# A change to a kernel

A Trainium2 kernel in Tile. Each change is traced through the code before it is run; then its result is given, and at the end why.

## The inputs

From the reference program:

~~~python
D_MODEL = 1024
BATCH = 1
SEQ = 512
DEPTH = 1
HEAD_DIM = 64
N_HEADS = D_MODEL // HEAD_DIM
SWA_Q_HEADS = 3 * N_HEADS // 8
NSA_Q_HEADS = SWA_Q_HEADS
FOX_HEADS = N_HEADS - SWA_Q_HEADS - NSA_Q_HEADS
KV_HEADS = 2
GQA_GROUP = SWA_Q_HEADS // KV_HEADS
Q_BLOCK = 128
SWA_WINDOW = 128
CMP_BLOCK = 32
CMP_STRIDE = 16
SEL_BLOCK = 64
SEL_TOP_N = 8
NSA_WINDOW = 512
SEL_Q_CHUNK = 32
SEL_FORCE = 1.0e4
FORGET_BIAS_INIT = 3.0
N_EXPERTS = 32
TOP_K = 4
D_EXPERT = D_MODEL
SWIGLU_LIMIT = 7.0
SWIGLU_ALPHA = 1.702
MOE_BLOCK = 128
LN_EPS = 1e-5
FOX_W = FOX_HEADS * HEAD_DIM
SWA_QW = SWA_Q_HEADS * HEAD_DIM
NSA_QW = NSA_Q_HEADS * HEAD_DIM
KV_W = KV_HEADS * HEAD_DIM
COL_SIZES = (FOX_W, FOX_W, FOX_W, FOX_HEADS,
             SWA_QW, KV_W, KV_W,
             NSA_QW, KV_W, KV_W, KV_W, KV_W, KV_W, KV_W, 3 * NSA_Q_HEADS)
N_IN_COLS = sum(COL_SIZES)
FOX_F_OFFSET = 3 * FOX_W
kernel_name = "hybrid_fox_swa_nsa_moe_deepnorm"
_drawn_inputs = setup_inputs
def setup_inputs(seed: int = 0) -> dict:
    key = jax.random.key(seed)
    ks = jax.random.split(key, 18)
    beta = (8.0 * DEPTH) ** -0.25
    L, D = DEPTH, D_MODEL
    def nrm(k, shape, scale):
        return scale * jax.random.normal(k, shape, jnp.float32)
    x = nrm(ks[0], (BATCH, SEQ, D), 1.0)
    w_in = nrm(ks[1], (L, D, N_IN_COLS), D ** -0.5)
    b_in = nrm(ks[2], (L, N_IN_COLS), 0.01).at[:, FOX_F_OFFSET:FOX_F_OFFSET + FOX_HEADS].add(FORGET_BIAS_INIT)
    sinks = nrm(ks[3], (L, SWA_Q_HEADS), 0.5)
    cmp_pe = nrm(ks[4], (L, 2, CMP_BLOCK, HEAD_DIM), 0.02)
    cmp_w1 = nrm(ks[5], (L, 2, CMP_BLOCK * HEAD_DIM, HEAD_DIM), (CMP_BLOCK * HEAD_DIM) ** -0.5)
    cmp_w2 = nrm(ks[6], (L, 2, HEAD_DIM, HEAD_DIM), HEAD_DIM ** -0.5)
    w_out = nrm(ks[7], (L, D, D), beta * D ** -0.5)
    ln1_g = 1.0 + nrm(ks[8], (L, D), 0.02)
    ln1_b = nrm(ks[9], (L, D), 0.02)
    router_w = nrm(ks[10], (L, D, N_EXPERTS), D ** -0.5)
    router_b = nrm(ks[11], (L, N_EXPERTS), 0.01)
    w_gate_up = nrm(ks[12], (L, N_EXPERTS, D, 2 * D_EXPERT), D ** -0.5)
    b_gate_up = nrm(ks[13], (L, N_EXPERTS, 2 * D_EXPERT), 0.01)
    w_down = nrm(ks[14], (L, N_EXPERTS, D_EXPERT, D), beta * D_EXPERT ** -0.5)
    b_down = nrm(ks[15], (L, N_EXPERTS, D), 0.01)
    ln2_g = 1.0 + nrm(ks[16], (L, D), 0.02)
    ln2_b = nrm(ks[17], (L, D), 0.02)
    return {"x": x, "w_in": w_in, "b_in": b_in, "sinks": sinks,
            "cmp_pe": cmp_pe, "cmp_w1": cmp_w1, "cmp_w2": cmp_w2, "w_out": w_out,
            "ln1_g": ln1_g, "ln1_b": ln1_b, "router_w": router_w, "router_b": router_b,
            "w_gate_up": w_gate_up, "b_gate_up": b_gate_up, "w_down": w_down,
            "b_down": b_down, "ln2_g": ln2_g, "ln2_b": ln2_b}
def setup_inputs(seed=0):
    import zlib
    import numpy as np
    out = dict(_drawn_inputs(seed))
    spreads = {}
    factors = {'sinks': 4.712,
     'cmp_pe': 8.0,
     'router_b': 3.604,
     'b_gate_up': 8.0,
     'b_down': 8.0,
     'ln2_g': 2.858,
     'ln2_b': 2.874}
    for name, (base, spread) in spreads.items():
        noise = np.random.default_rng([zlib.crc32(name.encode()), seed]).standard_normal(out[name].shape)
        drawn = base * np.exp(spread * noise) if base else spread * noise
        out[name] = jnp.asarray(drawn.astype(out[name].dtype))
    for name, factor in factors.items():
        out[name] = (out[name] * factor).astype(out[name].dtype)
    return out
~~~

## The kernel

This version passes the check below. Parts that the changes do not touch are left out, as marked.

~~~python
from contextlib import ExitStack
import concourse.bass as bass
import concourse.tile as tile
from concourse import mybir
from concourse._compat import with_exitstack
FT = mybir.dt.float32
I32 = mybir.dt.int32
BF = mybir.dt.bfloat16
FR = mybir.dt.float32r
U32 = mybir.dt.uint32
AF = mybir.ActivationFunctionType
OP = mybir.AluOpType
AX = mybir.AxisListType
PSUM = bass.MemoryType.PSUM
DRAM = bass.MemoryType.DRAM
P = 128
S = 512
D = 1024
NT = S // P
HD = 64
NC_CMP = 31
NE = 32
TOPK = 4
SL, NG, NQ = 32, 3, 4
CAP = SL * NG
# ... lines 26 to 32 stand in the diff
BIG = 1.0e30
SLOPES = [2.0 ** (-8.0 * i / 12) for i in range(1, 13)]
SWA_SL = SLOPES[0::2]
NSA_SL = SLOPES[1::2]
QSC = HD ** -0.5
C_FQ, C_FK, C_FV, C_FF = 0, 256, 512, 768
C_SQ, C_SK, C_SV = 772, 1156, 1284
C_NQ, C_NKC, C_NVC, C_NKS, C_NVS, C_NKW, C_NVW, C_NG = 1412, 1796, 1924, 2052, 2180, 2308, 2436, 2564
R_FQ, R_FK, R_SQ, R_SK, R_SV, R_NQ, R_NKC, R_NVC, R_NKS, R_NKW = 0, 2, 4, 7, 8, 9, 12, 13, 14, 16
N_ROWS = 18
def dram_ap(ap, offset, dims):
    return bass.AP(tensor=ap.tensor, offset=ap.offset + offset, ap=dims)
@with_exitstack
def layer(ctx, tc, x, w_in, b_in, sinks, cmp_pe, cmp_w1, cmp_w2, w_out, ln1_g, ln1_b,
          router_w, router_b, w_gate_up, b_gate_up, w_down, b_down, ln2_g, ln2_b, out, dbg=None):
# ... lines 48 to 50 left out
    orow = out.rearrange("b s d -> (b s) d")
    consts = ctx.enter_context(tc.tile_pool(name="consts", bufs=1))
    dpool = ctx.enter_context(tc.tile_pool(name="dpool", bufs=1, space=DRAM))
    x1d = dpool.tile([S * NQ, 256], FT, name="x1d")
    accd = dpool.tile([S * NQ, 256], FT, name="accd")
    chunks = []
    order = []
    for e in range(NE + 1):
        if e < NE:
            order += [("gu", e, k) for k in range(8)]
        if e > 0:
            order += [("dn", e - 1, n) for n in range(4)]
    wt = {}
    state = {"next": 0}
    def fetch(pool, pin=False):
        kind, e, k = order[state["next"]]
        t = pool.tile([P, 2, 1024], FT, name="wring", tag="wring")
# ... lines 68 to 72 left out
        if pin:
            tc.keep_in_program_order(ins)
        wt[order[state["next"]]] = t
        state["next"] += 1
    ident = consts.tile([P, P], FT, name="ident")
    slots = []
    def ring_pool(n):
        p = ctx.enter_context(tc.tile_pool(name=f"ring{len(slots)}", bufs=n, side="left", reuse_waits="tile"))
        slots.extend([p] * n)
    def x1_pool():
        p = ctx.enter_context(tc.tile_pool(name="x1p", bufs=1, side="left", reuse_waits="tile"))
        return (p.tile([P, NT, 1024], FT, name="x1all"), p.tile([G, 2048], BF, name="bpart"),
                p.tile([G, NE], BF, name="bsel"))
    def token_pool():
        p = ctx.enter_context(tc.tile_pool(name="xgp", bufs=1, side="left", reuse_waits="tile"))
        return [p.tile([P, 768], FT, name=f"xg{i}") for i in range(3)]
    def prefetch(n=NE, pin=False):
        for _ in range(min(n, len(slots) - state["next"])):
            fetch(slots[state["next"]], pin)
    routing, x1all, bpart, bsel, xgb = attention(tc, locals())
    moe(ctx, tc, locals())
def attention(tc, env):
    nc = tc.nc
    ident, xrow = env["ident"], env["xrow"]
# ... lines 97 to 99 left out
    left, right, heads = ExitStack(), ExitStack(), ExitStack()
    def pool(stack, name, bufs=1, **kw):
        return stack.enter_context(tc.tile_pool(name=name, bufs=bufs, side="right" if stack in (right, heads) else "left",
                                                reuse_waits="tile", **kw))
# ... lines 104 to 108 left out
    psum = right.enter_context(tc.tile_pool(name="psum", bufs=2, space=PSUM))
    late = ExitStack()
    mix_n = late.enter_context(tc.tile_pool(name="mix_n", bufs=1, side="right", reuse_waits="tile"))
    wp = late.enter_context(tc.tile_pool(name="wp", bufs=3, side="right", reuse_waits="tile"))
    nsa = ExitStack()
    hpool = nsa.enter_context(tc.tile_pool(name="heads", bufs=1, side="right", reuse_waits="tile"))
    nsap = nsa.enter_context(tc.tile_pool(name="nsap", bufs=1, side="right", reuse_waits="tile"))
    proj = ExitStack()
    xp = proj.enter_context(tc.tile_pool(name="xp", bufs=1, side="left"))
    cmp_ = ExitStack()
    cp = cmp_.enter_context(tc.tile_pool(name="cmp", bufs=1, side="left"))
# ... lines 120 to 122 left out
    nc.vector.tensor_scalar(ident, dist[:, S - P:], 0.0, None, op0=OP.is_equal)
    routing = Routing(tc, env["consts"], dist)
    nc.scalar.preload_act_table_set("natural_log_exp_and_others")
    xr = [cp.tile([P, D], FT, name="xr", tag="c4", bufs=6) for _ in range(NT)]
    def load_x(t):
        for h in range(2 if t == 0 else 1):
            cs = slice(h * 512, (h + 1) * 512) if t == 0 else slice(0, D)
            nc.sync.dma_start(xr[t][:, cs], xrow[t * P:(t + 1) * P, cs])
    def load_piece(segs, k0=0, k1=8):
        n = sum(m for _, m in segs)
# ... lines 133 to 139 left out
    def split_piece(piece, eng=nc.gpsimd, pin=False):
# ... lines 141 to 144 left out
        ins = nc.scalar.copy(h[:, :m], raw[:, :m])
        if pin:
            tc.keep_in_program_order(ins)
        eng.tensor_tensor(l[:, :m], raw[:, :m], h[:, :m].bitcast(FT), op=OP.subtract)
# ... lines 149 to 158 left out
    nc.vector.tensor_scalar(tri, dist[:, S - P:], 0.0, BIG, op0=OP.is_lt, op1=OP.mult)
# ... lines 160 to 172 left out
    nc.vector.tensor_scalar(bcm, bc, 0.0, BIG, op0=OP.is_lt, op1=OP.mult)
# ... lines 174 to 176 left out
    for h in range(6):
        nc.vector.tensor_scalar(bcs[:, :, h, :], bc, NSA_SL[h], None, op0=OP.mult)
# ... lines 179 to 183 left out
    for t in range(NT):
        for a in range(2):
            pt = psum.tile([P, S], FT, name="xTp", tag="pj" if a else "pt")
            for k in range(4):
                nc.tensor.transpose(pt[:, k * P:(k + 1) * P], xr[t][:, (4 * a + k) * P:(4 * a + k + 1) * P], ident)
            v = pt.rearrange("p (k q) -> p k q", k=4)
            dst = (slice(None), slice(4 * a, 4 * a + 4), slice(t * P, (t + 1) * P))
            nc.scalar.copy(xh[dst], v)
            nc.vector.tensor_tensor(xl[dst], v, xh[dst].bitcast(FT), op=OP.subtract)
# ... lines 193 to 195 left out
    nc.tensor.transpose(bps[:, :N_ROWS], brow, ident[:N_ROWS, :N_ROWS])
# ... lines 197 to 200 left out
    def proj_t(c0, row):
# ... lines 202 to 206 left out
        for q in ((0, 256), (256, S)) if row == R_NKC else ((0, S),):
            qs = slice(*q)
            for k in range(8):
                for n_, (a, b) in enumerate(((wh, xh), (wh, xl), (wl, xh))):
# ... lines 211 to 213 left out
        nc.scalar.activation(t, ps, AF.Identity, bias=bscl[:, row:row + 1], scale=scl[:, row:row + 1])
        return t
    HALF = [slice(0, HD), slice(HD, P)]
    def query_pair(c0, row, dst0, dst1, eng=nc.vector):
        t = proj_t(c0, row)
        for h, d in enumerate((dst0, dst1)):
            a, b = HALF[h], HALF[1 - h]
            nc.scalar.copy(d[a, :], t[a, :])
            eng.tensor_tensor(d[b, :], t[a, :], d[a, :].bitcast(FT), op=OP.subtract)
    def key_pair(c0, row, dst0, dst1, eng=nc.vector):
        t = proj_t(c0, row)
        for h, (dh, dl) in enumerate((dst0, dst1)):
            a, b = HALF[h], HALF[1 - h]
            nc.scalar.copy(dh[a, :], t[a, :])
            eng.tensor_tensor(dl[a, :], t[a, :], dh[a, :].bitcast(FT), op=OP.subtract)
            nc.scalar.copy(dh[b, :], t[a, :])
            nc.vector.tensor_copy(dl[b, :], dl[a, :].bitcast(FT))
    def proj_v(segs, dst, bias):
        n = sum(m for _, m in segs)
        halves = [split_piece(load_piece(segs, 4 * a, 4 * a + 4)) for a in range(2)]
        for t in range(NT):
            ps = psum.tile([P, S], FT, name="pjv", tag="pj")
            for k in range(8):
                wh, wl = halves[k // 4]
                ts = slice(t * P, (t + 1) * P)
                for n_, (a, b) in enumerate(((xh, wh), (xh, wl), (xl, wh))):
                    nc.tensor.matmul(ps[:, :n], a[:, k, ts], b[:, k % 4, :], start=(k == 0 and n_ == 0),
                                     stop=(k == 7 and n_ == 2))
            nc.vector.tensor_add(dst[:, t, :], ps[:, :n], bias)
    def bias_rows(segs, name):
        n = sum(m for _, m in segs)
# ... lines 245 to 252 left out
    for u, (c0, row) in enumerate(((C_NKC, R_NKC), (C_NVC, R_NVC))):
# ... lines 254 to 256 left out
        w1c.append(w1t)
        x2 = cp.tile([P, 2, S], FT, name="x2", tag="c4", bufs=6)
        nc.vector.tensor_copy(x2[:HD, 0, :], k32[:HD, :])
        nc.scalar.copy(x2[HD:, 0, :S - 1], k32[:HD, 1:])
        nc.vector.tensor_copy(x2[:HD, 1, :], k32[HD:, :])
        nc.scalar.copy(x2[HD:, 1, :S - 1], k32[HD:, 1:])
        xs.append(x2)
# ... lines 264 to 275 left out
    for u in range(2):
        nc.tensor.transpose(pp[:, u * 16:(u + 1) * 16], pe_r[:, u], ident[:16, :16])
# ... lines 278 to 280 left out
    for u in range(2):
        blk = cp.tile([P, 16, 2, NC_CMP], FT, name="blk", tag="c4", bufs=6)
        for h in range(2):
            src = xs[u][:, h]
            wnd = bass.AP(tensor=src.tensor, offset=src.offset, ap=[list(src.ap[0]), [2, 16], [16, NC_CMP]])
            (nc.gpsimd if h else nc.vector).tensor_tensor(blk[:, :, h, :], wnd,
                                                          peT[:, u, :, None].to_broadcast([P, 16, NC_CMP]), op=OP.add)
# ... lines 288 to 296 left out
    nc.scalar.activation(x3, x3, AF.Exp, scale=-2.0 * 0.7978845608028654)
# ... lines 298 to 310 left out
    for h in range(6):
        r = slice(32 * (h % 4), 32 * (h % 4 + 1))
        vp = psum.tile([P, S], FT, name="vp", tag="sc", bufs=3)
# ... lines 314 to 329 left out
    for a, m in ((0, 4), (1, 2)):
        cs = psum.tile([P, S], FT, name="cs", tag="sc", bufs=3)
# ... lines 332 to 337 left out
    for i0 in (0, 2):
        pt = psum.tile([P, 2, 192], FT, name="cpt", tag="pt")
# ... lines 340 to 351 left out
    nc.scalar.activation(cma, cma, AF.Exp, scale=-1.0)
# ... lines 353 to 360 left out
    for i in range(NT):
        pt = psum.tile([P, S], FT, name="pt", tag="pt")
# ... lines 363 to 375 left out
    def soft(ps, n, bias, slope, init, nm, den, pr=None):
# ... lines 377 to 381 left out
    def probs_t(pr, n, r, pool=False, more=None):
# ... lines 383 to 386 left out
        pt = psum.tile([P, S], FT, name="pt", tag="pt")
# ... lines 388 to 440 left out
    mix_fs = late.enter_context(tc.tile_pool(name="mix_fs", bufs=1, side="right", reuse_waits="tile"))
    hpool = pool(heads, "heads")
    fox = ExitStack()
    fp = fox.enter_context(tc.tile_pool(name="fox", bufs=1, side="left", reuse_waits="tile"))
# ... lines 445 to 450 left out
    nc.scalar.activation(z, z, AF.Exp, scale=-1.0)
    nc.scalar.activation(z, z, AF.Ln, bias=1.0)
# ... lines 453 to 471 left out
    part = fp.tile([P, S], BF, name="cpart")
    dec = fp.tile([P, S], BF, name="dec")
    nc.vector.tensor_copy(part, cr)
    nc.gpsimd.tensor_tensor(cr, cr, part, op=OP.subtract)
    nc.vector.tensor_scalar(dec, part, sel[:, 0:1], None, op0=OP.mult)
    for j in (1, 2):
        part = fp.tile([P, S], BF, name="cpart")
# ... lines 479 to 512 left out
    sp = swa.enter_context(tc.tile_pool(name="swa", bufs=1, side="right", reuse_waits="tile"))
# ... lines 514 to 520 left out
    nc.vector.tensor_scalar(bs, bd, float(P), BIG, op0=OP.is_ge, op1=OP.mult)
# ... lines 522 to 527 left out
    pt = psum.tile([P, S], FT, name="pt", tag="pt")
# ... lines 529 to 536 left out
    x1all, bpart, bsel = env["x1_pool"]()
    env["ring_pool"](NA[0])
    outq = []
    def load_out(q):
        cs = slice(q * 256, (q + 1) * 256)
# ... lines 542 to 584 left out
    nc.vector.tensor_reduce(sel, ident[:G, :G].rearrange("p (j e) -> p e j", j=3), AX.X, OP.add)
    nc.vector.tensor_copy(bsel, sel)
    for c in range(4):
        cs = slice(c * 512, (c + 1) * 512)
        r = work.tile([P, S], FT, name="bres", tag="q32", bufs=2)
        for j in range(3):
            nc.sync.dma_start(r[j * NE:(j + 1) * NE, :], env["b_gate_up"][0, :, cs])
        nc.scalar.copy(bpart[:, cs], r[:G, :])
        nc.vector.tensor_tensor(r[:G, :], r[:G, :], bpart[:, cs], op=OP.subtract)
        for j in (1, 2):
            nc.scalar.copy(bpart[j * NE:(j + 1) * NE, cs], r[j * NE:(j + 1) * NE, :])
        j = slice(2 * NE, G)
        nc.vector.tensor_tensor(r[j, :], r[j, :], bpart[j, cs], op=OP.subtract)
        nc.scalar.copy(bpart[j, cs], r[j, :])
    swa.close()
    heads.close()
# ... lines 601 to 603 left out
    def fold():
        gps = psum.tile([P, S], FT, name="gps", tag="sc", bufs=3)
        nc.tensor.transpose(gps[:, :16], gbr, ident[:16, :16])
        nc.vector.tensor_copy(gbT, gps[:, :16].rearrange("p (j k) -> p j k", j=2))
        rps = psum.tile([P, S], FT, name="rps", tag="sc", bufs=3)
        for j in range(2):
            for k in range(8):
                nc.tensor.matmul(rps[:, j * NE:(j + 1) * NE], gbT[:, j, k:k + 1].to_broadcast([P, P]), rw[:, k, :],
# ... lines 612 to 614 left out
        nc.vector.tensor_tensor(rw, rw, gbT[:, 0, :, None].to_broadcast([P, 8, NE]), op=OP.mult)
    lp = psum.tile([P, NT, P], FT, name="lp", tag="ot", bufs=1)
    def turn(t, q):
        pt = psum.tile([P, S], FT, name="pt", tag="pt")
        for k in range(2):
            kk = 2 * q + k
            ins = nc.tensor.transpose(pt[:, k * P:(k + 1) * P], x1all[:, t, kk * P:(kk + 1) * P], ident)
            if q == 3:
                tc.keep_in_program_order(ins)
        x1t = work.tile([P, 2, P], FT, name="x1t", tag="x1t", bufs=2)
        nc.scalar.copy(x1t, pt[:, :256].rearrange("p (k q) -> p k q", k=2))
        for k in range(2):
            nc.tensor.matmul(lp[:, t, :NE], x1t[:, k, :], rw[:, 2 * q + k, :], start=(t == q == k == 0),
                             stop=(q == 3 and k == 1), skip_group_check=True)
    def router(t, rs):
        lg = routing.gd[:, t, :]
        nc.vector.scalar_tensor_tensor(lg, rsum, rs[:, 1:2], rb, op0=OP.mult, op1=OP.add)
        nc.vector.scalar_tensor_tensor(lg, lp[:, t, :NE], rs[:, 0:1], lg, op0=OP.mult, op1=OP.add)
        routing.pick(small, t, lg)
    picked = []
    def select(t):
        if t == 0:
            picked.extend(psum.tile([P, 4, CAP], FT, name="sel", tag="sc", bufs=3) for _ in range(2))
        for k in range(8):
            tc.keep_in_program_order(
                nc.tensor.matmul(picked[k // 4][:, k % 4, :], x1all[:, t, k * P:(k + 1) * P], routing.oh0[:, t, :],
                                 start=(t == 0 and k % 4 == 0), stop=(t == NT - 1), skip_group_check=True))
    def first_rows(xt):
        for k in range(8):
            nc.scalar.activation(xt[:, k % 2::2, SL * (k // 2):SL * (k // 2 + 1)],
                                 picked[k // 4][:, k % 4, :].rearrange("p (g s) -> p g s", g=NG), AF.Identity,
                                 scale=gbT[:, 0, k:k + 1], bias=gbT[:, 1, k:k + 1])
    def scaled(t, gb):
        for a in range(2):
            v = x1all[:, t, a * S:(a + 1) * S]
            eng = nc.gpsimd if NORM1[t][a] == "p" else nc.vector
            eng.tensor_tensor(v, v, gb[:, 0, a * S:(a + 1) * S], op=OP.mult)
            eng.tensor_tensor(v, v, gb[:, 1, a * S:(a + 1) * S], op=OP.add)
        nc.scalar.dma_start(env["x1d"].rearrange("(s c) d -> s (c d)", c=NQ)[t * P:(t + 1) * P, :], x1all[:, t, :])
    mix = {5 + c: (mnh, mnl, c) for c in range(3)}
    mix.update({c: (mfh, mfl, c) for c in range(5)})
    st = rsm.tile([P, NT, 4, 6], FT, name="bnst")
    def product(q, t, rows, first, last, ps, parts):
        ts = slice(t * P, (t + 1) * P)
        for r in rows:
            mh, ml, c = mix[r]
            wh, wl = parts[r // 4]
            for n_, (a, b) in enumerate(((mh, wh), (mh, wl), (ml, wh))):
                ins = nc.tensor.matmul(ps, a[:, c, ts], b[:, r % 4, :], start=(first and r == rows[0] and n_ == 0),
                                       stop=(last and r == rows[-1] and n_ == 2), skip_group_check=True)
                if q == 3:
                    tc.keep_in_program_order(ins)
    def residual(q, t, ps):
        cs = slice(q * 256, (q + 1) * 256)
        nc.vector.scalar_tensor_tensor(x1all[:, t, cs], x1all[:, t, cs], ALPHA, ps, op0=OP.mult, op1=OP.add)
        nc.vector.bn_stats(st[:, t, q, :], x1all[:, t, cs])
    def close(t):
        turn(t, 3)
        mv = small.tile([P, 2], FT, name="mv", tag="mv")
        nc.vector.bn_aggr(mv, st[:, t])
        rs = small.tile([P, 2], FT, name="rs", tag="rs")
        nc.scalar.activation(rs[:, 0:1], mv[:, 1:2], AF.Ln, bias=routing.eps)
        nc.scalar.activation(rs[:, 0:1], rs[:, 0:1], AF.Exp, scale=-0.5)
        nc.vector.scalar_tensor_tensor(rs[:, 1:2], mv[:, 0:1], -1.0, rs[:, 0:1], op0=OP.mult, op1=OP.mult)
        router(t, rs)
        for a in range(2):
            v = x1all[:, t, a * S:(a + 1) * S]
            nc.scalar.activation(v, v, AF.Identity, bias=rs[:, 1:2], scale=rs[:, 0:1])
    fold()
    for q in range(4):
        parts = [split_piece(outq.pop(0)) for _ in range(2)]
# ... lines 686 to 689 left out
        if q < 3:
            pss = [psum.tile([P, 2, 256], FT, name="op", tag="pj") for _ in range(2)]
            halves = ([5, 6, 7, 4], [0, 1, 2, 3]) if q == 0 else ([4, 5, 6, 7], [0, 1, 2, 3])
            for n_, rows in enumerate(halves):
# ... lines 694 to 698 left out
        else:
            for t in range(NT):
# ... lines 701 to 703 left out
                if t == NT - 1:
                    late.close()
                    xgb = env["token_pool"]()
                    env["ring_pool"](NA[2])
                    gb = env["slots"][-1].tile([P, 2, D], FT, name="gb", tag="wring")
                    for j, src in enumerate((env["ln1_g"], env["ln1_b"])):
                        nc.sync.dma_start(gb[:, j], dram_ap(src, 0, [[0, P], [1, D]]))
                    env["prefetch"](NA[2] - 1, True)
                if t > 1:
                    routing.place(work, psum, t - 2)
                if t > 0:
                    close(t - 1)
            close(NT - 1)
            select(0)
            routing.place(work, psum, 2)
            select(1)
            routing.place(work, psum, 3)
            select(2)
            select(3)
            first_rows(xgb[0].rearrange("p (a q) -> p a q", a=6))
            routing.gates_of(rsm, work)
            for t in range(NT):
                scaled(t, gb)
    right.close()
    return routing, x1all, bpart, bsel, xgb
class Routing:
    def __init__(self, tc, pool, dist):
# ... lines 731 to 733 left out
        self.msk = pool.tile([P, NT, NE], BF, name="msk")
        self.pos = pool.tile([P, NE, NT], FT, name="pos")
        self.val = pool.tile([P, NE, NT, 5], BF, name="val")
# ... lines 737 to 742 left out
        self.us = pool.tile([P, P], BF, name="us")
        nc.vector.tensor_scalar(self.us, dist[:, S - P:], 0.0, None, op0=OP.is_lt)
        self.mhalf = pool.tile([P, 1], FT, name="mhalf")
        nc.gpsimd.memset(self.mhalf, -0.5)
        self.eps = pool.tile([P, 1], FT, name="eps")
        nc.gpsimd.memset(self.eps, EPS)
        self.on = pool.tile([P, P], BF, name="on")
        nc.gpsimd.memset(self.on, 1.0)
        self.slot = pool.tile([P, NG * P], BF, name="slot")
        nc.gpsimd.iota(self.slot, pattern=[[SL, NG], [0, NQ], [1, SL]], base=0, channel_multiplier=0, **kw)
# ... lines 753 to 758 left out
        nc.vector.tensor_reduce(self.cm, cf[:, 1:4], AX.X, OP.add)
        nc.vector.tensor_scalar(self.cm, self.cm, -float(NQ), None, op0=OP.add)
        self.big = pool.tile([P, 1], FT, name="big")
        nc.vector.tensor_scalar(self.big, pio, float(NQ * S), self.cm, op0=OP.add, op1=OP.subtract)
    def pick(self, small, t, lg):
# ... lines 764 to 769 left out
        nc.vector.tensor_tensor(oh, self.ie[:, :, None].to_broadcast([P, NE, TOPK]),
                                i8[:, None, :TOPK].to_broadcast([P, NE, TOPK]), op=OP.is_equal)
        nc.vector.tensor_reduce(self.msk[:, t, :], oh, AX.X, OP.max)
    def place(self, work, psum, t):
        nc, msk = self.nc, self.msk
# ... lines 775 to 777 left out
        for u in range(t + 1):
            self.tc.keep_in_program_order(
                nc.tensor.matmul(pp[:, :NE], self.us if u == t else self.on, msk[:, u, :], start=(u == 0), stop=(u == t)))
        nc.scalar.copy(self.pos[:, :, t], pp[:, :NE])
        nc.vector.scalar_tensor_tensor(self.oh0[:, t, :].rearrange("p (g s) -> p g s", g=NG),
                                       self.slot.rearrange("p (g c s) -> p g c s", g=NG, c=NQ)[:, :, 0, :],
                                       self.pos[:, 0, t:t + 1], msk[:, t, 0:1][:, :, None].to_broadcast([P, NG, SL]),
                                       op0=OP.is_equal, op1=OP.mult)
        nc.scalar.activation(self.val[:, :, t, 1], msk[:, t, :], AF.Copy, scale=float(512 * t))
    def gates_of(self, pool, work):
        nc, gd = self.nc, self.gd
        gs = pool.tile([P, NT], FT, name="gs")
        nc.vector.tensor_scalar(gs, self.v8[:, :, 0], -1.0, None, op0=OP.mult)
        for t in range(NT):
            nc.scalar.activation(gd[:, t, :], gd[:, t, :], AF.Exp, bias=gs[:, t:t + 1])
        r1 = work.tile([P, NT * NE], FT, name="r1", tag="q32", bufs=2).rearrange("p (t e) -> p t e", t=NT)
        part = [self.val[:, :, :, j].rearrange("p e t -> p t e") for j in (0, 2, 3, 4)]
        nc.vector.tensor_scalar(part[0], self.msk, self.tokp, None, op0=OP.mult)
        nc.vector.tensor_tensor(gd, gd, self.msk, op=OP.mult)
        nc.vector.tensor_reduce(gs, gd, AX.X, OP.add)
        nc.vector.reciprocal(gs, gs)
        nc.vector.tensor_tensor(gd, gd, gs[:, :, None].to_broadcast([P, NT, NE]), op=OP.mult)
        nc.vector.tensor_copy(part[1], gd)
        nc.vector.tensor_tensor(r1, gd, part[1], op=OP.subtract)
        nc.vector.tensor_copy(part[2], r1)
        nc.vector.tensor_tensor(part[3], r1, part[2], op=OP.subtract)
    def places(self, a, pos, pin=False):
        n = pos.shape[1]
        ins = self.nc.vector.tensor_tensor(a, self.slot[:, None, :].to_broadcast([P, n, NG * P]),
                                           pos[:, :, None].to_broadcast([P, n, NG * P]), op=OP.is_equal)
        if pin:
            self.tc.keep_in_program_order(ins)
        return a
    def listed(self, ip, o, a, val):
        for g in range(NG):
# ... lines 813 to 815 left out
    def rows(self, pool, v, n, ix):
        nc = self.nc
        inv = pool.tile([P, n, NG], FT, name="inv", tag="inv")
        nc.vector.tensor_scalar(inv, v[:, :, :, 0], 0.0, self.big, op0=OP.is_equal, op1=OP.mult)
        nc.vector.scalar_tensor_tensor(inv, v[:, :, :, 0], self.cm, inv, op0=OP.add, op1=OP.add)
        nc.vector.tensor_add(ix, inv, v[:, :, :, 1])
    def gates(self, pool, v, n, gw):
        g = pool.tile([P, n, NG], FT, name="gsum", tag="inv")
        self.nc.vector.tensor_add(g, v[:, :, :, 4], v[:, :, :, 3])
        self.nc.vector.tensor_add(gw, g, v[:, :, :, 2])
def moe(ctx, tc, env):
    nc = tc.nc
    ident, routing, x1all = env["ident"], env["routing"], env["x1all"]
    x1d, accd, fetch, order, wt, state = (env[k] for k in ("x1d", "accd", "fetch", "order", "wt", "state"))
    slots, orow, bpart, bsel = env["slots"], env["orow"], env["bpart"], env["bsel"]
    b_gate_up, b_down, xgb = env["b_gate_up"], env["b_down"], env["xgb"]
    rt = ctx.enter_context(tc.tile_pool(name="rt", bufs=1, side="right", reuse_waits="tile"))
    mk = ctx.enter_context(tc.tile_pool(name="mk", bufs=2, side="right", reuse_waits="tile"))
    msm = ctx.enter_context(tc.tile_pool(name="msm", bufs=4, side="right", reuse_waits="tile"))
    psg = ctx.enter_context(tc.tile_pool(name="psg", bufs=1, space=PSUM))
    pst = ctx.enter_context(tc.tile_pool(name="pst", bufs=3, space=PSUM))
    nring = len(slots)
    gups = psg.tile([P, NG, 512], FT, name="gu")
    yaps = psg.tile([P, NQ, 256], FT, name="ya")
    def fetch_next(pin=False):
        if state["next"] < len(order):
            fetch(slots[state["next"] % nring], pin)
    def loads():
        bd = [mk.tile([P, 6, P], FT, name="bd", tag="at").rearrange("p a b -> p (a b)") for _ in range(2)]
        for hf in range(2):
            for t in range(NT):
                tc.keep_in_program_order(nc.sync.dma_start(bd[hf][t * NE:(t + 1) * NE, :512],
                                                           b_down[0, :, hf * 512:(hf + 1) * 512]))
        return bd
    def start_sum(bd):
        gt = rt.tile([P, P], FT, name="gt")
        gp = pst.tile([P, 512], FT, name="gp", tag="tr")
        nc.tensor.transpose(gp[:, :P], routing.gd.rearrange("p t e -> p (t e)"), ident)
        nc.vector.tensor_copy(gt, gp[:, :P])
        for t in range(NT):
            r = slice(t * NE, (t + 1) * NE)
            for hf in range(2):
                sl = slice(hf * 512, (hf + 1) * 512)
                ps = pst.tile([P, 512], FT, name="ip", tag="tr")
                nc.tensor.matmul(ps, gt[r, :], bd[hf][r, :512], start=True, stop=True)
                nc.vector.scalar_tensor_tensor(x1all[:, t, sl], x1all[:, t, sl], ALPHA, ps, op0=OP.mult, op1=OP.add)
            nc.gpsimd.dma_start(accd.rearrange("(s c) d -> s (c d)", c=NQ)[t * P:(t + 1) * P, :], x1all[:, t, :])
    nbi = rt.tile([P, NE + 1], I32, name="nbi")
    thr = rt.tile([P, NE], I32, name="thr")
    def count():
        cnt = rt.tile([P, NE], FT, name="cnt")
        cp = pst.tile([P, 512], FT, name="cp", tag="tr")
        for t in range(NT):
            nc.tensor.matmul(cp[:, :NE], routing.on, routing.msk[:, t, :], start=(t == 0), stop=(t == NT - 1))
        nc.vector.tensor_copy(cnt, cp[:, :NE])
        nbf = rt.tile([P, NE + 1], FT, name="nbf")
        nc.vector.tensor_scalar(nbf[:, :NE], cnt, float(CAP), None, op0=OP.is_gt)
        cge = rt.tile([P, NE], FT, name="cge")
# ... lines 874 to 878 left out
        nc.vector.tensor_scalar(thr, cnt, float(2 * SL), None, op0=OP.is_gt)
    bases = [0, 1] + list(range(2, NE, 2))
    ixs, gwt = {}, {}
    def plan(e0):
        n = next((b for b in bases if b > e0), NE) - e0
        ip = pst.tile([P, 512], FT, name="ixp", tag="tr")
        for e in range(n):
            a = mk.tile([P, NT, NG * P], BF, name="places", tag="places")
            routing.places(a, routing.pos[:, e0 + e], pin=e0 == 1)
            routing.listed(ip, e * 5 * NG, lambda t: a[:, t], routing.val[:, e0 + e])
        v = mk.tile([P, n, NG, 5], FT, name="ixv", tag="ixv")
        nc.vector.tensor_copy(v, ip[:, :n * 5 * NG].rearrange("p (e g v) -> p e g v", g=NG, v=5))
        ix = rt.tile([P, n, NG], I32, name="ix", tag="ix", bufs=3)
        gw = rt.tile([P, n, NG], FT, name="gw", tag="gw", bufs=3)
        routing.rows(msm, v, n, ix)
        routing.gates(msm, v, n, gw)
        for e in range(n):
            ixs[e0 + e] = [ix[:, e, g:g + 1] for g in range(NG)]
            gwt[e0 + e] = [gw[:, e, g:g + 1] for g in range(NG)]
    for i in (1, 2):
        nc.gpsimd.memset(xgb[i], 0.0)
    def gather(ix, i):
        xg = xgb[i % 3]
        for g in range(NG):
            nc.gpsimd.indirect_dma_start(out=xg[:, g * 256:(g + 1) * 256], out_offset=None, in_=x1d,
                                         in_offset=bass.IndirectOffsetOnAxis(ap=ix[g], axis=0),
                                         bounds_check=NQ * S - 1, oob_is_err=False)
        return xg
    def transposed(src, tag, bufs):
        dst = mk.tile([P, 6, P], FT, name=tag, tag=tag, bufs=bufs)
        for a, n in ((0, 4), (4, 2)):
            pt = pst.tile([P, 512], FT, name="tp", tag="tr")
            for u in range(n):
                tc.keep_in_program_order(
                    nc.tensor.transpose(pt[:, u * P:(u + 1) * P], src[:, (a + u) * P:(a + u + 1) * P], ident))
            nc.scalar.copy(dst[:, a:a + n], pt[:, :n * P].rearrange("p (u q) -> p u q", q=P))
        return dst
    def listed(xt, k, g):
        return xt[:, 2 * g + k % 2, SL * (k // 2):SL * (k // 2 + 1)]
# ... lines 918 to 920 left out
    def groups(more, full, part):
        full()
        if more is None:
            part()
        else:
            with tc.If(more > 0):
                part()
    def gate_up(xt, weights, pick, more=None, between={}):
        ps = gups
        def column_tiles(lhs, w, start, stop, gs):
            for g in gs:
                for c in range(NQ):
                    nc.tensor.matmul(ps[SL * c:SL * (c + 1), g, :], lhs(g), w[:, c * 512:(c + 1) * 512], start=start,
                                     stop=stop)
        def rows(w, k, gs):
            if k == 0:
                column_tiles(lambda g: pick.to_broadcast([G, SL]), bpart, True, False, gs)
            column_tiles(lambda g: listed(xt, k, g), w, False, k == 7, gs)
        step = 1 if more is None else 2
        for k0 in range(0, 8, step):
            ws = {}
            def full():
                for k in range(k0, k0 + step):
                    ws[k] = weights(k).rearrange("p a c -> p (a c)")
                    rows(ws[k], k, range(2))
            groups(more, full, lambda: [rows(w, k, range(2, NG)) for k, w in ws.items()])
            between.get(k0 + step - 1, lambda: None)()
        return ps
    def act(ps):
        v = ps.rearrange("p g (f u) -> p g f u", u=2)
        ga = mk.tile([P, 3, 256], FT, name="ga", tag="ga", bufs=1)
        nc.vector.tensor_scalar(ga, v[:, :, :, 0], 7.0, None, op0=OP.min)
        up = mk.tile([P, 3, 256], FT, name="up", tag="up", bufs=1)
        nc.vector.tensor_scalar(up, v[:, :, :, 1], 7.0, -7.0, op0=OP.min, op1=OP.max)
        sg = mk.tile([P, 3, 256], FT, name="sg", tag="sg", bufs=1)
        nc.scalar.activation(sg, ga, AF.Sigmoid, scale=1.702)
# ... lines 957 to 963 stand in the diff
                for g in gs:
                    for c in range(NQ):
                        nc.tensor.matmul(ya[SL * c:SL * (c + 1), g, :], listed(at, k, g),
                                         w[:, k % 2, c * 256:(c + 1) * 256], start=(k == 0 and g % 2 == 0),
                                         stop=(k == 7), skip_group_check=True)
        for k0 in (0, 4):
            ws = {}
            def full():
                for k in (k0, k0 + 2):
# ... lines 973 to 987 stand in the diff
            w = wt.pop((kind, e, k))
            fetch_next()
# ... lines 990 to 995 stand in the diff
        xgs[e] = gather(ixs[e], e)
    start = loads()
    hid = act(gate_up(xgb[0].rearrange("p (a q) -> p a q", a=6), ring("gu", 0), bsel[:, 0:1], None,
                      {3: lambda: begin(1), 5: lambda: plan(0), 6: lambda: (start_sum(start), count()), 7: lambda: (fetch_next(), begin(2))}))
    xt = transposed(xgs.pop(1), "xt", 1)
    more = {}
    for e in range(1, NE + 1):
        if e < NE:
            at = []
            if e + 2 < NE:
# ... lines 1006 to 1020 stand in the diff
    extra = ctx.enter_context(tc.tile_pool(name="more", bufs=2))
    w_gate_up, w_down = env["w_gate_up"], env["w_down"]
    wm = [slots[-1].tile([P, 2, 1024], FT, name=f"wm{k}", tag="wring") for k in range(4)]
    why = "a count of blocks, at most ceil(S / CAP)"
    nmax = -(-S // CAP) - 1
    some = nc.values_load(nbi[0:1, NE:NE + 1], min_val=0, max_val=nmax, skip_runtime_bounds_check_because=why)
    with tc.If(some > 0):
        with tc.For_i(0, NE) as e:
            pick = extra.tile([G, 1], BF, name="pick", bufs=1)
            nc.vector.tensor_copy(pick, bsel[:, bass.ds(e, 1)])
            col = extra.tile([P, NT], FT, name="col", bufs=1)
            cval = extra.tile([P, NT, 5], BF, name="cval", bufs=1)
            nc.vector.tensor_copy(col[:, None, :], routing.pos[:, bass.ds(e, 1), :])
            nc.vector.tensor_copy(cval[:, None], routing.val[:, bass.ds(e, 1), :, :])
            nb = nc.values_load(nbi[0:1, bass.ds(e, 1)], min_val=0, max_val=nmax,
                                skip_runtime_bounds_check_because=why)
            with tc.For_i(0, nb):
                nc.vector.tensor_scalar(col, col, -float(CAP), None, op0=OP.add)
                ip = pst.tile([P, 512], FT, name="ixp", tag="tr")
                a = mk.tile([P, NT, NG * P], BF, name="places", tag="places")
                routing.places(a, col)
                routing.listed(ip, 0, lambda t: a[:, t], cval)
                v = extra.tile([P, 1, NG, 5], FT, name="vm", bufs=1)
                nc.vector.tensor_copy(v, ip[:, :5 * NG].rearrange("p (e g v) -> p e g v", g=NG, v=5))
                ix = extra.tile([P, 1, NG], I32, name="ixm", bufs=1)
                gw = extra.tile([P, 1, NG], FT, name="gwm", bufs=1)
                routing.rows(msm, v, 1, ix)
                routing.gates(msm, v, 1, gw)
                ixg = [ix[:, 0, g:g + 1] for g in range(NG)]
                def stream(src, view):
                    def get(k):
                        t = wm[k % 4]
                        nc.sync.dma_start(t, view(src, k))
                        return t
                    return get
                def gu_view(w, k):
                    return w[0, bass.ds(e, 1), k * P:(k + 1) * P, :].rearrange("o p (a c) -> (o p) a c", a=2)
                def dn_view(w, k):
                    return w[0, bass.ds(e, 1), k * 256:(k + 1) * 256, :].rearrange("o (a p) c -> p (o a) c", p=P)
                xg = gather(ixg, 0)
                hm = act(gate_up(transposed(xg, "xt", 1), stream(w_gate_up, gu_view), pick))
                down(transposed(hm, "at", 2), stream(w_down, dn_view), ixg, [gw[:, 0, g:g + 1] for g in range(NG)])
# ... lines 1063 to 1093 stand in the diff
_OUTS = [((1, 512, 1024), 'float32')]
def kernel(**inputs):
    import numpy as _np
    import concourse.bacc as _bacc
    import concourse.tile as _tile
    from concourse import mybir as _mybir
    from concourse.bass_utils import run_bass_kernel_spmd as _run
    nc = _bacc.Bacc("TRN2", target_bir_lowering=False, num_devices=1)
    arrays, args = {}, []
    for name in _INS:
        a = _np.ascontiguousarray(inputs[name])
        arrays[f"in_{name}_dram"] = a
        args.append(nc.dram_tensor(f"in_{name}_dram", a.shape, _mybir.dt.from_np(a.dtype), kind="ExternalInput").ap())
    for i, (shape, dtype) in enumerate(_OUTS):
        dt = _mybir.dt.from_np(_np.dtype(dtype))
        args.append(nc.dram_tensor(f"out_{i}_dram", shape, dt, kind="ExternalOutput").ap())
# ... lines 1110 to 1113 left out
~~~

## The check

Each version is built for the chip and then run in the instruction-level simulator with its race detector on. The run must end, and the outputs must be finite and agree with the reference within bounds. A version can fail by a data race, a semaphore race, a deadlock, NaN or inf, wrong values, a read of memory that it has not written, or a refusal by the build. The simulator fills memory that was never written with NaN and refuses most reads of bytes that still belong to an earlier tile. Tile gives a tile its slot at its first write; tiles of one tag take their slots in the order in which the code first writes them, while other ready work may be reordered; a deadlock over slots is found when the kernel is built.

## Change 1, to the kernel above

~~~diff
--- before.py
+++ after.py
@@ -26,7 +26,6 @@
 G = 3 * NE
 NA = (7, 6, 5)
 NORM1 = ["pp", "vv", "pv", "vv"]
-NORM2 = ["vp", "vp", "mv", "vv"]
 PRN, PTN = 6, 3
 ALPHA = 2.0 ** 0.25
 EPS = 1e-5
@@ -957,7 +956,7 @@
         nc.vector.tensor_mul(ga, ga, sg)
         nc.vector.scalar_tensor_tensor(ga, up, 1.0, ga, op0=OP.add, op1=OP.mult)
         return ga.rearrange("p g f -> p (g f)")
-    def down(at, weights, ix, gw, more=None):
+    def down(at, weights, ix, gw, more=None, y=None):
         ya = yaps
         def rows(w, k0, gs):
             for k in (k0, k0 + 1):
@@ -973,15 +972,19 @@
                     ws[k] = weights(k // 2)
                     rows(ws[k], k, range(2))
             groups(more, full, lambda: [rows(w, k, range(2, NG)) for k, w in ws.items()])
-        y = mk.tile([P, 768], FT, name="y", tag="y", bufs=1)
+        kept = y is not None
+        if not kept:
+            y = mk.tile([P, 768], FT, name="y", tag="y", bufs=1)
         sc = []
         for g in range(NG):
             cs = slice(g * 256, (g + 1) * 256)
             nc.scalar.activation(y[:, cs], ya[:, g, :], AF.Copy, scale=gw[g])
+            if kept:
+                continue
             sc.append(nc.gpsimd.indirect_dma_start(out=accd, out_offset=bass.IndirectOffsetOnAxis(ap=ix[g], axis=0),
                                                    in_=y[:, cs], in_offset=None, bounds_check=NQ * S - 1,
                                                    oob_is_err=False, compute_op=OP.add))
-        for a, b in ((0, 1), (0, 2), (1, 2)):
+        for a, b in () if kept else ((0, 1), (0, 2), (1, 2)):
             tc.declare_no_dep(sc[b].ins, sc[a].ins, reason="a token is in an expert's list once")
     def ring(kind, e):
         def get(k):
@@ -990,6 +993,23 @@
             return w
         return get
     xgs = {}
+    identb = rt.tile([P, P], BF, name="identb")
+    nc.vector.tensor_copy(identb, ident)
+    spread, ylast = [], []
+    def last_places():
+        a = mk.tile([P, NT, NG * P], BF, name="places", tag="places")
+        routing.places(a, routing.pos[:, NE - 1])
+        w = slots[len(order) % nring + 1].tile([P, 2, 1024], FT, name="spread", tag="wring")
+        w = w.rearrange("p a c -> p (a c)")[:, :NG * NT * P].rearrange("p (g t q) -> p g t q", g=NG, t=NT)
+        for g in range(NG):
+            pt = pst.tile([P, 512], FT, name="tp", tag="tr")
+            for t in range(NT):
+                tc.keep_in_program_order(nc.tensor.matmul(pt[:, t * P:(t + 1) * P], a[:, t, g * P:(g + 1) * P], identb,
+                                                          start=True, stop=True))
+            nc.scalar.copy(w[:, g], pt.rearrange("p (t q) -> p t q", t=NT))
+        spread.append(w)
+        y = slots[len(order) % nring + 2].tile([P, 2, 1024], FT, name="ylast", tag="wring")
+        ylast.append(y.rearrange("p a c -> p (a c)")[:, :768])
     def begin(e):
         if e in bases:
             plan(e)
@@ -1006,15 +1026,16 @@
                 begin(e + 2)
             more[e] = third(e)
             ps = gate_up(xt, ring("gu", e), bsel[:, e:e + 1], more[e],
-                         {3: lambda: at.append(transposed(hid, "at", 2))})
+                         {3: lambda: at.append(transposed(hid, "at", 2)),
+                          5: lambda: last_places() if e == NE - 1 else None})
             if e + 1 < NE:
                 xt = transposed(xgs.pop(e + 1), "xt", 1)
         else:
             at = [transposed(hid, "at", 2)]
-        down(at[0], ring("dn", e - 1), ixs[e - 1], gwt[e - 1], more.pop(e - 1, None))
+        down(at[0], ring("dn", e - 1), ixs[e - 1], gwt[e - 1], more.pop(e - 1, None), ylast[0] if e == NE else None)
         if e < NE:
             hid = act(ps)
-    gb = slots[0].tile([P, 2, D], FT, name="gb2", tag="wring")
+    gb = slots[len(order) % nring].tile([P, 2, D], FT, name="gb2", tag="wring")
     for j, src in enumerate((env["ln2_g"], env["ln2_b"])):
         tc.keep_in_program_order(nc.sync.dma_start(gb[:, j], dram_ap(src, 0, [[0, P], [1, D]])))
     g2, b2 = gb[:, 0], gb[:, 1]
@@ -1063,31 +1084,43 @@
     av = accd.rearrange("(s c) d -> s (c d)", c=NQ)
     for t in range(NT):
         nc.sync.dma_start(x1all[:, t, :], av[t * P:(t + 1) * P, :])
-    norms = []
+    tr = [pst.tile([P, 512], FT, name="tr", tag="tr") for _ in range(3)]
+    sums = [gups[:, 0, :], gups[:, 1, :], gups[:, 2, :], *tr] + \
+        [yaps[:, 2 * a:2 * a + 2].rearrange("p c q -> p (c q)") for a in range(2)]
+    st = msm.tile([P, 2, 6], FT, name="bnst", tag="bnst")
+    part = msm.tile([P, NT, 2, 2], FT, name="part", bufs=1)
+    mv = msm.tile([P, NT, 2], FT, name="mv", bufs=1)
     for t in range(NT):
-        x1 = x1all[:, t, :]
-        mv = msm.tile([P, 2], FT, name="mv", tag="mv")
-        st = msm.tile([P, 2, 6], FT, name="bnst", tag="bnst")
+        for g in range(NG):
+            for c in range(NQ):
+                r = slice(SL * c, SL * (c + 1))
+                nc.tensor.matmul(sums[2 * t + c // 2][:, c % 2 * 256:(c % 2 + 1) * 256], spread[0][r, g, t, :],
+                                 ylast[0][r, g * 256:(g + 1) * 256], start=(g == 0 and c % 2 == 0), stop=False,
+                                 skip_group_check=True)
         for a in range(2):
-            nc.vector.bn_stats(st[:, a, :], x1[:, a * 512:(a + 1) * 512])
-        nc.vector.bn_aggr(mv, st)
-        rs = msm.tile([P, 2], FT, name="rs", tag="rs")
-        nc.vector.tensor_scalar(rs[:, 0:1], mv[:, 1:2], EPS, None, op0=OP.add)
-        nc.gpsimd.tensor_tensor(rs[:, 0:1], rs[:, 0:1], routing.mhalf, op=OP.pow)
-        if "v" * 2 != NORM2[t]:
-            nc.vector.scalar_tensor_tensor(rs[:, 1:2], mv[:, 0:1], -1.0, rs[:, 0:1], op0=OP.mult, op1=OP.mult)
-        norms.append((mv, rs))
-    for t, (mv, rs) in enumerate(norms):
+            nc.tensor.matmul(sums[2 * t + a], ident, x1all[:, t, a * S:(a + 1) * S], start=False, stop=True,
+                             skip_group_check=True)
+        if t == 0:
+            for a in range(2):
+                nc.vector.bn_stats(st[:, a, :], sums[a])
+            nc.vector.bn_aggr(mv[:, 0], st)
+            nc.vector.tensor_scalar(mv[:, 0, 1:2], mv[:, 0, 1:2], EPS, None, op0=OP.add)
+        else:
+            for a in range(2):
+                v = x1all[:, t, a * S:(a + 1) * S]
+                nc.scalar.activation(v, sums[2 * t + a], AF.Copy, scale=1.0 / D, accum_out=part[:, t, 0, a:a + 1])
+                nc.scalar.activation(v, sums[2 * t + a], AF.Square, scale=D ** -0.5, accum_out=part[:, t, 1, a:a + 1])
+            nc.vector.tensor_tensor(mv[:, t, :], part[:, t, :, 0], part[:, t, :, 1], op=OP.add)
+            neg = msm.tile([P, 1], FT, name="neg", tag="neg")
+            nc.vector.scalar_tensor_tensor(neg, mv[:, t, 0:1], mv[:, t, 0:1], mv[:, t, 1:2], op0=OP.mult,
+                                           op1=OP.subtract)
+            nc.vector.tensor_scalar(mv[:, t, 1:2], neg, -1.0, EPS, op0=OP.mult, op1=OP.add)
+        nc.gpsimd.tensor_tensor(mv[:, t, 1:2], mv[:, t, 1:2], routing.mhalf, op=OP.pow)
         for a in range(2):
-            cs = slice(a * 512, (a + 1) * 512)
+            cs = slice(a * S, (a + 1) * S)
             v = x1all[:, t, cs]
-            if NORM2[t][a] == "v":
-                nc.vector.scalar_tensor_tensor(v, v, mv[:, 0:1], g2[:, cs], op0=OP.subtract, op1=OP.mult)
-                nc.vector.scalar_tensor_tensor(v, v, rs[:, 0:1], b2[:, cs], op0=OP.mult, op1=OP.add)
-            else:
-                nc.scalar.activation(v, v, AF.Identity, bias=rs[:, 1:2], scale=rs[:, 0:1])
-                (nc.vector if NORM2[t][a] == "m" else nc.gpsimd).tensor_tensor(v, v, g2[:, cs], op=OP.mult)
-                nc.gpsimd.tensor_tensor(v, v, b2[:, cs], op=OP.add)
+            nc.vector.scalar_tensor_tensor(v, sums[2 * t + a], mv[:, t, 0:1], g2[:, cs], op0=OP.subtract, op1=OP.mult)
+            nc.vector.scalar_tensor_tensor(v, v, mv[:, t, 1:2], b2[:, cs], op0=OP.mult, op1=OP.add)
             nc.sync.dma_start(orow[t * P:(t + 1) * P, cs], v)
 _INS = ['x', 'w_in', 'b_in', 'sinks', 'cmp_pe', 'cmp_w1', 'cmp_w2', 'w_out', 'ln1_g', 'ln1_b', 'router_w',
         'router_b', 'w_gate_up', 'b_gate_up', 'w_down', 'b_down', 'ln2_g', 'ln2_b']
~~~

### Trace

1. Hunks in diff order.
 - `NORM2` is removed.
 - `down` gains `y=None`. With a given `y` it skips the three scatter-adds into `accd` and their `declare_no_dep` calls.
 - New `identb` (bf16, pool `rt`) and `last_places`. The latter takes a `places` tile, two `wring` tiles from `slots[len(order) % nring + 1]` and `+ 2`, and three `tr` PSUM tiles.
 - The expert loop gains key 5 in `between` and passes `ylast[0]` at `e == NE`.
 - `gb2` moves to `slots[len(order) % nring]`.
 - The tail builds eight banks of `sums`, adds `spread` times `ylast` and `ident` times `x1all`, and normalizes from PSUM.

2. Ring slots. `len(order)` is 32·8 + 32·4 = 384. The ring call for `NA[1]` is not printed; taking 7 + 6 + 5 = 18, 384 % 18 = 6. `slots[6]` is in the first pool (7 buffers), `slots[7]` and `slots[8]` in the second. The last fetches 378 to 383 take positions 0 to 5, so `gb2` takes the buffer of fetch 366. Expert 31's gate-up is 368 to 375 and dn 29 is 364 to 367, so 366 is dn 29, n=2. `spread` takes the buffer of 367 (dn 29, n=3) and `ylast` that of 368 (gu 31, k=0).

3. Can the second pool deadlock? For e=31 `more` is not None, so `step` is 2 and `between` fires at 1, 3, 5, 7. At 5, weights 368 to 373 have been used, and with 18 fetches ahead index 383 has already been asked for. Fetch 367's last reader, the down of expert 29, came in the e=30 trip. Fetch 368's readers end in this `gate_up`, while `ylast` is first written in the final `down`. No cycle appears. `spread` needs 3·4·128 = 1536 elements and `ylast` 768, each within 2048.

4. Is each new buffer written before it is read? `nc.scalar.copy(w[:, g], ...)` covers all three g, and the `activation` in `down` covers all 768 columns of `y`. `part[:, t]` is filled in all four places for t ≥ 1 before the add, and `mv[:, 0]` by `bn_aggr`. Unused list rows carry a zero gate times finite `xgb` data, because `memset(xgb[i], 0.0)` fills tiles 1 and 2 and `first_rows` tile 0. No unwritten read is visible.

5. Layout of `spread`. The matmul gives out[q, token] = `a[token, t, g*128+q]`, since `identb` passes the columns through. `slot` has pattern `[[SL, NG], [0, NQ], [1, SL]]`, so column g·128 + 32c + s holds 32g + s, the same for all four c. Row 32c + s of group g therefore marks tokens whose `pos` is 32g + s. `ya` puts column quarter c on rows 32c to 32c+31, which matches `spread[0][r, g, t, :]` with `ylast[0][r, g*256:...]`. The quarter goes to bank 2t + c//2 at (c%2)·256. The geometry is right.

6. Does `spread` hold ones only for tokens that chose expert 31? `places` computes `is_equal` of `slot` against `pos` and nothing else. `place` sets `pos` by `nc.scalar.copy(self.pos[:, :, t], pp[:, :NE])`, where `pp` is the product of `us` (or `on`) with `msk`: the number of earlier tokens that chose the expert. That count exists for every token, chosen or not. If tokens 3 and 9 are the first two choosers, tokens 0, 1, 2 and 3 all have `pos` 0, and tokens 4 to 9 all have 1.

7. Does something mask it later? In the list path, yes. `val` lane 0 is `self.msk` times `tokp`, lane 1 is `msk` scaled by 512t, and the gate lanes come from `gd` multiplied by `self.msk`. Unchosen tokens thus add zero to `listed`. `oh0`, used as a selection matrix by itself, multiplies by `msk[:, t, 0:1]`. `last_places` has neither factor. Lines 775 to 777 are left out, but the first printed matmul has `start=(u == 0)`, so `pp` is that count, and the copy writes it unchanged.

8. Effect. In the final product, tokens 0 to 2 of the example each receive row 0 of `ylast`, already scaled by token 3's gate. With `TOP_K` 4 of 32 experts, about 64 of 512 tokens choose expert 31, so most of the others get an expert output that is not theirs. Only those after the last chooser escape, because their row has gate zero, and those with `pos` of 96 or more, if any. Every bias and weight is of ordinary scale, so the error is far above rounding. The result stays finite.

9. PSUM accumulation in `sums`. Bank counts are 3 for `gups`, 3 for `tr` and 2 for `yaps`: 8. `start` is set at g=0 and c even. The c odd half finds its bits clear and overwrites, then later g add, as the Trainium skill's page on PSUM states for disjoint columns. `ident` with `start=False, stop=True` adds `accd`'s rows. In `last_places` every matmul has `start=True` and none accumulates, so clearing the bits is harmless.

10. Row tiles. `c=0` reads partitions 0 to 31 and `c=1` partitions 32 to 63, adjacent on TensorE, and both write `sums[2 * t]`. The PSUM page warns that different row tiles may not access one bank at the same time and that software must order them. The earlier `start_sum` gives each of its row tiles its own `ps`. Here queue order is all the printed code provides. This is a real hazard on the chip; whether the simulator's detector models two TensorE instructions this way is not settled by the code.

11. Norm arithmetic. `part` sums x/D and x²/D over two halves, `neg` is mean² − E[x²], then −neg + EPS, then pow −0.5 on SBUF only. Each VectorE `scalar_tensor_tensor` has one PSUM tensor (`sums`) and one SBUF tensor. The `activation` writes to `v` follow the `ident` matmul's read of `x1all`, a dependence on tracked tiles. No fault there.

12. Weighing. The missing mask in `spread` is certain on every schedule and spoils most tokens with finite values. The shared bank of the row tiles is possible but depends on what the detector checks. Space, ring order and operands give no earlier stop. The forecast is a run that ends and disagrees with the reference.

Verdict before the run: it gives wrong values (chance of passing: 4 in 100).

### Result

The version failed with a data race.

~~~text
PsumBankConflict: PSUM bank conflict (core 0): PE WRITE(gu_3864) and the earlier PE WRITE(gu_3864) both use PSUM bank 0, partitions 0-31, and nothing orders them: the earlier instruction is PE instruction #9033 and engine PE is only synchronized with PE instructions through #9032. PSUM collision: two Tensor Engine matmuls from different row tiles (stationary operands at SBUF partitions 0 and 32, tiling mode 32x128) write the same PSUM bank quadrant (partitions 0-127 and 0-127) without ordering. The PE array runs different row tiles of one tiling mode concurrently; on trn2 this is NRT error 1004 (PSUM_COLLISION) at 4 or more fp32 columns per matmul and silently wrong sums at 1-2 columns.
Prior Instruction I-14144 :  PE Matmult wait:S[Activation_49]>=603 out=[dt.float32@gu_3864_set:[[1536, 128], [1, 256]]] in=[dt.float32@ylast_13527_set:[[2048, 32], [1, 256]], dt.float32@spread_13508_set:[[2048, 32], [1, 128]]] start_tensor_calc=True stop_tensor_calc=False tile_size=(32, 128) tile_position=(0, 0) 
Current Instruction I-14145 :  PE Matmult out=[dt.float32@gu_3864_set+256:[[1536, 128], [1, 256]]] in=[dt.float32@ylast_13527_set+65536:[[2048, 32], [1, 256]], dt.float32@spread_13508_set+65536:[[2048, 32], [1, 128]]] start_tensor_calc=False stop_tensor_calc=False tile_size=(32, 128) tile_position=(32, 0) 
~~~

## Trying a fix

Step 10 found it: I-14144 and I-14145 are c=0 and c=1, row tiles at partitions 0 and 32, writing columns 0 and 256 of `sums[0]` in bank 0. The repair uses full-height operands with zeroed quarters, and also adds the mask missing in steps 6 and 7.

~~~diff
--- before.py
+++ after.py
@@ -979,7 +979,11 @@
         for g in range(NG):
             cs = slice(g * 256, (g + 1) * 256)
+            if kept:
+                for c in range(NQ):
+                    r = slice(SL * c, SL * (c + 1))
+                    nc.scalar.activation(y[c // 2][r, g, c % 2 * 256:(c % 2 + 1) * 256], ya[r, g, :], AF.Copy,
+                                         scale=gw[g][r, :])
+                continue
             nc.scalar.activation(y[:, cs], ya[:, g, :], AF.Copy, scale=gw[g])
-            if kept:
-                continue
             sc.append(nc.gpsimd.indirect_dma_start(out=accd, out_offset=bass.IndirectOffsetOnAxis(ap=ix[g], axis=0),
                                                    in_=y[:, cs], in_offset=None, bounds_check=NQ * S - 1,
@@ -1000,4 +1004,5 @@
         a = mk.tile([P, NT, NG * P], BF, name="places", tag="places")
         routing.places(a, routing.pos[:, NE - 1])
+        nc.vector.tensor_tensor(a, a, routing.msk[:, :, NE - 1:NE].to_broadcast([P, NT, NG * P]), op=OP.mult)
         w = slots[len(order) % nring + 1].tile([P, 2, 1024], FT, name="spread", tag="wring")
         w = w.rearrange("p a c -> p (a c)")[:, :NG * NT * P].rearrange("p (g t q) -> p g t q", g=NG, t=NT)
@@ -1009,6 +1014,9 @@
             nc.scalar.copy(w[:, g], pt.rearrange("p (t q) -> p t q", t=NT))
         spread.append(w)
-        y = slots[len(order) % nring + 2].tile([P, 2, 1024], FT, name="ylast", tag="wring")
-        ylast.append(y.rearrange("p a c -> p (a c)")[:, :768])
+        for h in range(2):
+            y = slots[len(order) % nring + 2 + h].tile([P, 2, 1024], FT, name=f"ylast{h}", tag="wring")
+            y = y.rearrange("p a c -> p (a c)")[:, :NG * S].rearrange("p (g q) -> p g q", g=NG)
+            nc.gpsimd.memset(y, 0.0)
+            ylast.append(y)
     def begin(e):
         if e in bases:
@@ -1033,5 +1041,5 @@
         else:
             at = [transposed(hid, "at", 2)]
-        down(at[0], ring("dn", e - 1), ixs[e - 1], gwt[e - 1], more.pop(e - 1, None), ylast[0] if e == NE else None)
+        down(at[0], ring("dn", e - 1), ixs[e - 1], gwt[e - 1], more.pop(e - 1, None), ylast if e == NE else None)
         if e < NE:
             hid = act(ps)
@@ -1093,8 +1101,6 @@
     for t in range(NT):
         for g in range(NG):
-            for c in range(NQ):
-                r = slice(SL * c, SL * (c + 1))
-                nc.tensor.matmul(sums[2 * t + c // 2][:, c % 2 * 256:(c % 2 + 1) * 256], spread[0][r, g, t, :],
-                                 ylast[0][r, g * 256:(g + 1) * 256], start=(g == 0 and c % 2 == 0), stop=False,
+            for a in range(2):
+                nc.tensor.matmul(sums[2 * t + a], spread[0][:, g, t, :], ylast[a][:, g, :], start=(g == 0), stop=False,
                                  skip_group_check=True)
         for a in range(2):
~~~

Every product into `sums` now contracts over 128 partitions, so no two row tiles meet in a bank, and zeros keep each quarter in its columns. The mask removes tokens that did not choose expert 31. Each `ylast` view takes 1536 of 2048 elements; the second likely takes the buffer of fetch 369, whose readers precede the final `down`. New risks are slot order, quarter-height activations and left-out lines; they weigh less than the two faults closed. Chance of passing: 80 in 100.

The patched version passed the check.

The run confirms that the patched version ends and agrees with the reference; it was not run on a chip. The patch cures the fault: all products into `sums` use the same full-height row tile, for which queue order is enough. It gives up the overlap of row tiles, takes a second `ylast` ring tile and replaces three activations by twelve. The forecast's "likely takes the buffer of fetch 369" rests on a left-out ring call. The mask was tested only together with the rest, so the run does not prove it alone. `start_sum` needs no mending.

## Why change 1 failed

The rule is on the Trainium skill's PSUM page: different row tiles may not access one bank at the same time, and software must keep them apart. Queue order on TensorE does not do so. A chip would be harmed: error 1004 at 4 or more columns per matmul, here 256.

Before the change the tail had no such products: `down` scattered every expert's rows into `accd` by DMA, and the norm read `x1all`. The row tiles in `start_sum` each write their own `ps`.

The second fault has its own rule: `pos` is a count held for every token, so a matrix made from it by `is_equal` selects only choosers once it is multiplied by `msk`.

The trace in hindsight. Step 10 reached the cause and then set it aside. It wrote that whether the detector models two TensorE instructions this way "is not settled by the code", and step 12 ranked the hazard as only "possible". The skill page that it cited had settled the rule for the chip, and c=0 and c=1 follow each other with nothing between them. The check's own list names a data race, and the result reports this bank conflict as one. Step 12's forecast, a run that ends with wrong values, was therefore false: the run stopped at the race. Step 10's contrast with `start_sum` was the sign to follow.

Step 9's argument from disjoint columns holds for the written bits; it does not speak to the concurrency of row tiles.

Step 11 says that each VectorE `scalar_tensor_tensor` has one PSUM tensor, which is false. Only the one that subtracts the mean reads `sums`; the one that adds `b2` and the one that writes `neg` read SBUF alone. None takes two tensors from PSUM, so its finding of no fault stands.

Steps 6 to 8 named a second fault, the missing mask. The failing run stopped before any comparison, so no run shows its effect. The patched version multiplies `a` by `routing.msk[:, :, NE - 1:NE]`, which zeroes unchosen tokens before `spread` is built.

To carry over. When a change adds matmuls whose operands cover only some of the 128 partitions, list for each start partition the PSUM bank and the 32-partition quadrants its output lands in; two row tiles of one tiling mode writing the same quadrant of one bank need separate banks or quadrants, an ordering, or one row tile (here a full-height operand) in their place, since TensorE queue order does not keep them apart.
